# A change to a kernel

A Trainium2 kernel in Tile. Each change is traced through the code before it is run; then its result is given, and at the end why.

## The inputs

From the reference program:

~~~python
D_MODEL = 1024
BATCH = 1
SEQ = 256
DEPTH = 2
N_BRANCHES = 4
BRANCH_WIDTH = D_MODEL // N_BRANCHES
MOBA_HEADS = 4
MOBA_HEAD_DIM = BRANCH_WIDTH // MOBA_HEADS
MOBA_BLOCK = 256
MOBA_TOPK = 3
Q_BLOCK = 128
CONV_WIDTH = 3
POOL_WINDOWS = (2, 4, 8, 16)
POOL_GROUP = BRANCH_WIDTH // len(POOL_WINDOWS)
DIFF_HEADS = 4
DIFF_V_DIM = BRANCH_WIDTH // DIFF_HEADS
DIFF_QK_DIM = DIFF_V_DIM // 2
REL_BUCKETS = 32
REL_MAX_DIST = 128
N_ATTN_HEADS = MOBA_HEADS + DIFF_HEADS
N_MIX_SLICES = 10
W_IN_WIDTH = N_MIX_SLICES * BRANCH_WIDTH + N_BRANCHES * D_MODEL
D_FF_DENSE = 2816
N_EXPERTS = 8
TOP_K_EXPERTS = 2
D_FF_EXPERT = 3584
N_DENSE = (DEPTH + 1) // 2
N_MOE = DEPTH // 2
RMS_EPS = 1e-6
SUBLN_EPS = 1e-5
NEG_INF = -1e30
kernel_name = "hybrid_moba_conv_pool_diffattn_moe"
_drawn_inputs = setup_inputs
def setup_inputs(seed: int = 0) -> dict:
    key = jax.random.key(seed)
    ks = jax.random.split(key, 20)
    def nrm(k, shape, scale):
        return jax.random.normal(k, shape, jnp.float32) * scale
    return {
        "x": nrm(ks[0], (BATCH, SEQ, D_MODEL), 1.0),
        "bias_table": nrm(ks[1], (REL_BUCKETS, N_ATTN_HEADS), 0.5),
        "mix_norm_g": 1.0 + nrm(ks[2], (DEPTH, D_MODEL), 0.05),
        "w_in": nrm(ks[3], (DEPTH, D_MODEL, W_IN_WIDTH), D_MODEL ** -0.5),
        "conv_w": nrm(ks[4], (DEPTH, CONV_WIDTH, BRANCH_WIDTH), CONV_WIDTH ** -0.5),
        "pool_w": nrm(ks[5], (DEPTH, len(POOL_WINDOWS), POOL_GROUP, POOL_GROUP), POOL_GROUP ** -0.5),
        "pool_scale": 1.0 + nrm(ks[6], (DEPTH, BRANCH_WIDTH), 0.1),
        "diff_lambda": nrm(ks[7], (DEPTH, 4, DIFF_QK_DIM), 0.1),
        "diff_subln_g": 1.0 + nrm(ks[8], (DEPTH, DIFF_V_DIM), 0.05),
        "branch_proj": nrm(ks[9], (DEPTH, N_BRANCHES, BRANCH_WIDTH, D_MODEL), BRANCH_WIDTH ** -0.5),
        "w_out": nrm(ks[10], (DEPTH, D_MODEL, D_MODEL), D_MODEL ** -0.5),
        "ffn_norm_g": 1.0 + nrm(ks[11], (DEPTH, D_MODEL), 0.05),
        "dense_w1": nrm(ks[12], (N_DENSE, D_MODEL, D_FF_DENSE), D_MODEL ** -0.5),
        "dense_w3": nrm(ks[13], (N_DENSE, D_MODEL, D_FF_DENSE), D_MODEL ** -0.5),
        "dense_w2": nrm(ks[14], (N_DENSE, D_FF_DENSE, D_MODEL), D_FF_DENSE ** -0.5),
        "moe_router": nrm(ks[15], (N_MOE, D_MODEL, N_EXPERTS), D_MODEL ** -0.5),
        "moe_w1": nrm(ks[16], (N_MOE, N_EXPERTS, D_MODEL, D_FF_EXPERT), D_MODEL ** -0.5),
        "moe_w3": nrm(ks[17], (N_MOE, N_EXPERTS, D_MODEL, D_FF_EXPERT), D_MODEL ** -0.5),
        "moe_w2": nrm(ks[18], (N_MOE, N_EXPERTS, D_FF_EXPERT, D_MODEL), D_FF_EXPERT ** -0.5),
        "final_norm_g": 1.0 + nrm(ks[19], (D_MODEL,), 0.05),
    }
def setup_inputs(seed=0):
    import zlib
    import numpy as np
    out = dict(_drawn_inputs(seed))
    spreads = {}
    factors = {}
    for name, (base, spread) in spreads.items():
        noise = np.random.default_rng([zlib.crc32(name.encode()), seed]).standard_normal(out[name].shape)
        drawn = base * np.exp(spread * noise) if base else spread * noise
        out[name] = __import__('jax').numpy.asarray(drawn.astype(out[name].dtype))
    for name, factor in factors.items():
        out[name] = (out[name] * factor).astype(out[name].dtype)
    return out
~~~

## The kernel

This version passes the check below. Parts that the changes do not touch are left out, as marked.

~~~python
import math
from contextlib import ExitStack
import numpy as np
import concourse.bass as bass
import concourse.tile as tile
from concourse import mybir
F32 = mybir.dt.float32
F32R = mybir.dt.float32r
BF16 = mybir.dt.bfloat16
I32 = mybir.dt.int32
U32 = mybir.dt.uint32
AF = mybir.ActivationFunctionType
# ... lines 13 to 16 left out
P = 128
D = 1024
S = 256
KC = D // P
NT = S // P
DEPTH = 2
BW = 256
FF = 2816
NE = 8
# ... lines 26 to 34 left out
WARM = 36
RAW_BUFS = 3
SPLIT_BUFS = 3
RAW2_BUFS = 8
FINE = 20
# ... lines 40 to 57 left out
def _buckets():
# ... lines 59 to 63 left out
    oh = np.zeros((NBUCKET + 1, EXT), np.float32)
    for m in range(EXT):
        dist = 255 - m
# ... lines 67 to 74 stand in the diff
        self.nsplit = 0
        self.ntake = 0
    def load(self, n=1):
        for _ in range(n):
            if self.nraw == len(self.specs):
                return
            ap = self.specs[self.nraw]
            pool, tag = self.raws[self.nraw % len(self.raws)]
# ... lines 83 to 89 stand in the diff
            self.nraw += 1
    def start(self, parts):
        t, a = self.made[self.nsplit]
        hi = self.sp.tile([P, 2048], F32R, name="whi", tag="whi")
        lo = self.sp.tile([P, 2048], F32R, name="wlo", tag="wlo")
        n = 2048 // parts
        self.open = t, a, hi, lo, [slice(q * n, (q + 1) * n) for q in range(parts)]
    def high(self, q):
        t, a, hi, lo, cols = self.open
        self.nc.scalar.copy(out=hi[:, cols[q]], in_=t[:, cols[q]])
    def low(self, q):
        t, a, hi, lo, cols = self.open
        self.nc.vector.tensor_sub(lo[:, cols[q]], t[:, cols[q]], hi[:, cols[q]])
    def done(self):
        t, a, hi, lo, cols = self.open
        self.open = None
        self.made[self.nsplit] = (hi.rearrange("p (a b) -> p a b", a=a), lo.rearrange("p (a b) -> p a b", a=a))
        self.nsplit += 1
        self.load(self.nsplit + len(self.raws) - self.nraw)
# ... lines 109 to 115 stand in the diff
        if self.open is None:
            return
        for q in range(len(self.open[4])):
            self.low(q)
        self.done()
    def split(self, parts=1):
        self.begin(parts)
        self.finish()
    def ahead(self, n, parts=1):
        while self.nsplit < min(self.ntake + n, len(self.specs)):
            self.split(parts)
    def take(self, look=2, parts=1):
        self.ahead(1 + look, parts)
        r = self.made[self.ntake]
        self.made[self.ntake] = None
        self.ntake += 1
        return r
def trunk(tc, x, bias_table, mix_norm_g, w_in, conv_w, pool_w, pool_scale, diff_lambda, diff_subln_g,
          branch_proj, w_out, ffn_norm_g, dense_w1, dense_w3, dense_w2, moe_router, moe_w1, moe_w3,
          moe_w2, final_norm_g, identity, consts, mconsts, onehot, out):
    nc = tc.nc
    ctx = ExitStack()
    with ctx:
        ctx.enter_context(tc.manual_schedule())
        cp = ctx.enter_context(tc.tile_pool(name="cp", bufs=1))
# ... lines 141 to 144 left out
        rawp = ctx.enter_context(tc.tile_pool(name="rawp", bufs=RAW_BUFS))
        spl = ctx.enter_context(tc.tile_pool(name="spl", bufs=SPLIT_BUFS))
        np_ = ctx.enter_context(tc.tile_pool(name="np", bufs=2))
        hp = ctx.enter_context(tc.tile_pool(name="hp", bufs=1))
        sm = ctx.enter_context(tc.tile_pool(name="sm", bufs=4))
        def wk(name="wk"):
            return ps.tile([P, 512], F32, name=name, tag="wk")
# ... lines 152 to 154 left out
        def mm3(o, lhs, rhs, first, last):
            mm(o, lhsT=lhs[0], rhs=rhs[0], start=first, stop=False)
            mm(o, lhsT=lhs[0], rhs=rhs[1], start=False, stop=False)
            mm(o, lhsT=lhs[1], rhs=rhs[0], start=False, stop=last)
# ... lines 159 to 166 stand in the diff
        mix_cols = {n: i * BW for i, n in enumerate(["qa", "ka", "va", "xb", "bb", "cb", "pc", "qd", "kd", "vd"])}
        branch_order = (2, 1, 0, 3)
        specs = []
        for l in range(DEPTH):
            specs += [win_spec(l, mix_cols[n]) for n in mix_names]
            for b in branch_order:
                gates = [win_spec(l, 10 * BW + b * D + j * 256) for j in range(4)]
                proj = [branch_proj[l, b].rearrange("(k p) n -> p k n", p=P)]
                specs += proj + gates if b == branch_order[-1] else gates + proj
            wo = w_out[l].rearrange("(k p) n -> p k n", p=P)
            specs += [wo[:, 4 * k:4 * k + 4, n * 512:(n + 1) * 512] for n in range(2) for k in range(2)]
            if l % 2 == 0:
                j = l // 2
                up = [[w[j].rearrange("(k p) n -> p k n", p=P)[:, :, u * 256:(u + 1) * 256] for u in range(FF // 256)]
                      for w in (dense_w1, dense_w3)]
                dn = [dense_w2[j, u * 256:(u + 1) * 256, :].rearrange("(k p) n -> p k n", p=P) for u in range(FF // 256)]
                for u in range(FF // 256 + 1):
                    if u < FF // 256:
# ... lines 185 to 191 stand in the diff
        onesb = cp.tile([P, P], BF16, name="onesb")
# ... lines 193 to 200 stand in the diff
        nc.sync.dma_start(out=vrow[32:40, :], in_=final_norm_g.rearrange("(k p) -> k p", p=P))
        st.load(RAW_BUFS)
# ... lines 203 to 207 left out
        rt = cp.tile([P, KC, NE], F32, name="rt")
# ... lines 209 to 225 left out
        upperb = cp.tile([P, P], BF16, name="upperb")
# ... lines 227 to 231 left out
        sg = cp.tile([P, DEPTH], F32, name="sg")
        neglam = cp.tile([P, DEPTH], F32, name="neglam")
        bias = pre.tile([P, 8, S], F32, name="bias")
        def new_ss():
            return sm.tile([P, 2], F32, name="ss", tag="ss")
        def split_pair(pool, shape, tag, bufs=None):
            return (pool.tile(shape, F32R, name=tag + "h", tag=tag + "h", bufs=bufs),
                    pool.tile(shape, F32R, name=tag + "l", tag=tag + "l", bufs=bufs))
        def keep_warm(n):
            pt = wk("kw")
            for _ in range(n):
                mm(pt[:, 0:P], lhsT=onesb, rhs=onesb, start=True, stop=True)
        def spread(row, pt):
            for k in range(4):
                mm(pt[:, k * P:(k + 1) * P], lhsT=ident[0:40, row + k:row + k + 1].to_broadcast([40, P]), rhs=vrow,
                   start=True, stop=True)
        def sumsq(t, n, ss, guard=True):
            junk = np_.tile([P, 512], BF16, name="junk", tag="junk", bufs=1)
            nc.scalar.activation(out=junk, in_=xs[:, t, n * 512:(n + 1) * 512], func=AF.Square,
                                 accum_out=ss[:, n:n + 1])
            if n == 0 and guard:
                add_eps(ss)
        def add_eps(ss):
            nc.vector.tensor_scalar_add(ss[:, 0:1], ss[:, 0:1], D * RMS_EPS)
        def rstd(ss, r=None):
            v = sm.tile([P, 1], F32, name="v", tag="v")
            nc.vector.tensor_scalar(out=v, in0=ss[:, 1:2], scalar1=ss[:, 0:1], scalar2=1.0 / D, op0=ALU.add,
                                    op1=ALU.mult)
            if r is None:
                r = sm.tile([P, 1], F32, name="r", tag="r")
# ... lines 262 to 271 stand in the diff
                c = slice((4 * b + k) * P, (4 * b + k + 1) * P)
                mm(pt[:, k * P:(k + 1) * P], lhsT=xs[:, t, c], rhs=dg, start=True, stop=True)
            return pt
        def residual(t, n, pt):
            o = xs[:, t, n * 512:(n + 1) * 512]
            nc.vector.tensor_add(o, o, pt)
        class Norm:
            def __init__(self, row, tag):
                self.row = row
                self.hT = split_pair(hp, [P, KC, S], tag)
                self.ss = [new_ss() for _ in range(NT)]
                self.dg = [None] * NT
                self.h = {}
            def part(self, t, n):
# ... lines 286 to 293 stand in the diff
                pt = norm_rows(t, self.dg[t], b)
                g = vecs[:, self.row + 4 * b:self.row + 4 * b + 4].unsqueeze(2).to_broadcast([P, 4, P])
                h = pre.tile([P, 4, P], F32, name="h32", tag="h32", bufs=4)
                nc.vector.tensor_mul(h, pt.rearrange("p (k t) -> p k t", k=4), g)
                copy_act(self.hT[0][self.part_of(t, b)], h)
                self.h[t, b] = h
# ... lines 300 to 335 stand in the diff
            ext = mx.tile([8, EXT], F32, name="ext", tag="lg", bufs=2)
            nc.vector.tensor_copy(out=ext, in_=pe_[0:8, 0:EXT])
            scr = dp.tile([8, EXT], F32, name="scr")
            nc.gpsimd.dma_start(out=scr, in_=ext)
            hk = mx.tile([P, 8, S], F32, name="hk", tag="mg")
# ... lines 341 to 343 left out
        def setup_bias2(hk):
            for q in range(4):
                pb = wk("pb")
                mm(pb, lhsT=cmx[:, M_J:M_J + P], rhs=hk[:, 2 * q:2 * q + 2, :], start=True, stop=True)
                nc.vector.tensor_copy(out=bias[:, 2 * q:2 * q + 2, :], in_=pb.rearrange("p (h s) -> p h s", h=2))
        def setup_lam(mx):
            pv = wk("pv")
            nc.tensor.transpose(pv[:, 0:18], vrow2, ident[0:18, 0:18])
# ... lines 352 to 356 left out
            nc.vector.tensor_mul(rt, rt, vecs[:, r0:r0 + 8].unsqueeze(2).to_broadcast([P, KC, NE]))
            pr = mx.tile([P, DEPTH, 2, 32], F32, name="pr", tag="lg", bufs=2)
            nc.vector.tensor_mul(pr, dl[:, :, 0:4:2, :], dl[:, :, 1:4:2, :])
            sl = sm.tile([P, DEPTH, 2], F32, name="sl", tag="sl", bufs=1)
            nc.vector.tensor_reduce(out=sl, in_=pr, axis=AX.X, op=ALU.add)
            el = sm.tile([P, DEPTH, 2], F32, name="el", tag="el", bufs=1)
            nc.scalar.activation(out=el, in_=sl, func=AF.Exp)
# ... lines 364 to 380 stand in the diff
                for t in range(NT):
                    for k in range(KC):
                        c = slice(t * P, (t + 1) * P)
                        mm3(pt[:, t * BW:(t + 1) * BW], (hT[0][:, k, c], hT[1][:, k, c]),
                            (w[0][:, k, :], w[1][:, k, :]), k == 0, k == KC - 1)
                return pt
            u = {}
            y = [None] * 4
            def scores(q, k, os_, kk, c, h):
                maps = len(os_)
# ... lines 391 to 393 left out
                lgs, pts, out_ = [], [], []
                cols = ((0, P, P), (P, P + S, 0))
                for o in os_:
# ... lines 397 to 399 left out
                    pts.append(pt)
                for m in range(maps):
                    lg = mx.tile([P, P + S], F32, name="lg", tag="lg", bufs=2)
                    for t, (c0, c1, b0) in enumerate(cols):
                        nc.vector.tensor_tensor_reduce(out=lg[:, c0:c1], in0=pts[m][:, c0:c1], in1=bias[:, h, b0:S],
                                                       scale=-1.0, scalar=3.0e38, op0=ALU.add, op1=ALU.min,
                                                       accum_out=nm[:, m, t:t + 1])
                    lgs.append(lg)
                for m in range(maps):
                    p = mx.tile([P, P + S], F32, name="p", tag="p", bufs=3)
                    for t, (c0, c1, b0) in enumerate(cols):
                        nc.scalar.activation(out=p[:, c0:c1], in_=lgs[m][:, c0:c1], func=AF.Exp, scale=-1.0,
                                             bias=nm[:, m, t:t + 1], accum_out=sx[:, m, t:t + 1])
                    out_.append(p)
                return out_, rs, sx
            def transposed(p):
                pt = acc("tp")
                nc.tensor.transpose(pt[:, 0:P], p[:, 0:P], ident)
# ... lines 418 to 480 left out
                    on = mx.tile([P, 512], F32, name="on", tag="s2")
# ... lines 482 to 516 left out
            def pool_mm():
# ... lines 518 to 523 left out
                y[2] = split_pair(mx, [P, 2, S], "yc")
# ... lines 525 to 530 left out
            def conv():
                cv = mx.tile([P, 2, S], F32, name="cv", tag="t2", bufs=5)
# ... lines 533 to 536 left out
                        nc.vector.scalar_tensor_tensor(out=cv[:, c, :], in0=upad[:, c, i:i + S], scalar=w[i],
                                                       in1=cv[:, c, :], op0=ALU.mult, op1=ALU.add)
                u["cv"] = cv
            side = []
            def step():
                now = side.pop(0) if side else []
                st.begin()
                rest = [f() for f in now[:1] if f is not None]
                st.finish()
                for f in rest + now[1:]:
                    if f is not None:
                        f()
                st.ahead(3)
            a_steps = []
            for i in range(6):
                s = []
                s.append((lambda h=i: a_S(h)) if i < 4 else None)
                if 0 <= i - 1 < 4:
                    s.append(lambda h=i - 1: a_T(h))
                if 0 <= i - 2 < 4:
                    s.append(lambda h=i - 2: a_V(h))
                a_steps.append(s)
            d_steps = []
            for i in range(6):
                s = []
                s.append((lambda h=i: d_S(h)) if i < 4 else None)
                if 0 <= i - 1 < 4:
                    s.append(lambda h=i - 1: d_T(h))
                if 0 <= i - 2 < 4:
                    s.append(lambda h=i - 2: d_V(h))
# ... lines 567 to 581 stand in the diff
                        after.append(pool_sums)
                    elif name == "cb":
                        nc.vector.tensor_mul(upad[:, :, 2:], p3, u["xb"])
                        after.append(conv)
                    elif name == "bb":
                        cv = u["cv"]
                        nc.vector.tensor_mul(cv, p3, cv)
                        y[1] = split_pair(mx, [P, 2, S], "yb")
                        copy_act(y[1][0], cv)
                        nc.vector.tensor_sub(y[1][1], cv, y[1][0])
                        after.append(pool_mm)
                    else:
                        u[name] = mx.tile([P, 2, S], F32, name=name, tag=name)
                        sc = {"qa": 64 ** -0.5, "qd": 32 ** -0.5}.get(name, 1.0)
                        nc.scalar.activation(out=u[name], in_=p3, func=AF.Copy, scale=sc)
                if l == 0 and name == "va":
                    hk[0] = setup_bias(mx, oh)
                    after.append(lambda: setup_lam(mx))
                if l == 0 and name == "vd":
                    setup_bias2(hk[0])
                step()
                for f in after:
                    f()
                if name == ("vd" if l == 0 else "kd"):
                    side += a_steps
                if name == "vd":
                    side += d_steps
            mg = mx.tile([P, KC, S], F32, name="mg", tag="mg")
            def branch(b, w, j):
                pt = wk("bp")
                for g in range(2):
                    c = slice((2 * j + g) * P, (2 * j + g + 1) * P)
                    for k in range(2):
                        mm3(pt[:, g * S:(g + 1) * S], (w[0][:, k, c], w[1][:, k, c]),
                            (y[b][0][:, k, :], y[b][1][:, k, :]), k == 0, k == 1)
                return pt
            def gate():
                w = st.take(0)
                pt = proj_T(w)
                g = mx.tile([P, 512], F32, name="tg", tag="t2", bufs=5)
# ... lines 622 to 625 left out
            for bi, b in enumerate(branch_order[:-1]):
                tg = []
                for j in range(4):
                    tg.append(gate())
                    step()
                w = st.take(0)
# ... lines 632 to 638 left out
                step()
# ... lines 640 to 643 left out
            for j in range(4):
                pt = branch(b, w, j)
                o = mx.tile([P, 512], F32, name="pj", tag="t2", bufs=5)
                copy_act(o, pt)
                pj.append(o)
            step()
            mT = split_pair(hp, [P, KC, S], mtag)
            def merged(j):
                dst, hi, lo = mg_at(mg, j), mg_at(mT[0], j), mg_at(mT[1], j)
# ... lines 653 to 655 left out
            for j in range(4):
# ... lines 657 to 660 left out
                if j < 3:
                    step()
                merged(j)
            step()
            return mT
        def out_proj(mT, nxt, early):
            def block(pt, w2, t, ks):
                c = slice(t * P, (t + 1) * P)
                for k in ks:
                    w = w2[k // 4]
                    mm3(pt, (mT[0][:, k, c], mT[1][:, k, c]), (w[0][:, k % 4, :], w[1][:, k % 4, :]),
                        k == 0, k == KC - 1)
            hooks = []
            for n in range(2):
                w2 = [st.take(0), st.take(0)]
# ... lines 676 to 681 stand in the diff
                        block(pt, w2, t, (k,))
# ... lines 683 to 690 stand in the diff
                        st.ahead(1)
                    if n == 0 and t == 1:
# ... lines 693 to 710 stand in the diff
                f = slice(n * 512, (n + 1) * 512)
                gp = gT[i]
                for k in range(2):
# ... lines 714 to 724 stand in the diff
                copy_act(gf[0], sl)
                nc.vector.tensor_sub(gf[1], sl, gf[0])
                gT[i] = gp
                st.ahead(3)
                if 0 < i < NU - 1:
                    w = st.take(0)
                    for t in range(NT):
                        for n in range(2):
                            down(i - 1, w, t, n)
                    st.ahead(3)
            wl = [st.take(0), st.take(0)]
            for n in range(2):
                for q in range(2):
# ... lines 738 to 753 stand in the diff
                self.hn = hp.tile([P, NT, D], F32, name="hn", tag=tag + "h")
                self.ss = [new_ss() for _ in range(NT)]
                one = dict(bufs=1)
                self.r = sm.tile([P, NT], F32, name="rr", tag="rr", **one)
                self.lp = sm.tile([P, NT, NE], F32, name="lp", tag="lp", **one)
                self.lg = sm.tile([P, NT, NE], F32, name="lgr", tag="lgr", **one)
                self.m8 = sm.tile([P, NT, 8], F32, name="m8", tag="m8", **one)
                self.i8 = sm.tile([P, NT, 8], U32, name="i8", tag="i8", **one)
                self.fi = sm.tile([P, NT, 2], F32, name="fi", tag="fi", **one)
                self.oh = [sm.tile([P, NT, NE], F32, name=f"oh{q}", tag=f"oh{q}", **one) for q in range(2)]
                self.mkb = sm.tile([P, NT, NE], BF16, name="mkb", tag="mkb", **one)
                self.po = sm.tile([P, NT, NE], F32, name="po", tag="po", **one)
                self.sel = None
            def rows(self, t, ns=range(2)):
                for n in ns:
                    f = slice(n * 512, (n + 1) * 512)
                    nc.vector.scalar_tensor_tensor(out=self.hn[:, t, f], in0=xs[:, t, f], scalar=self.r[:, t:t + 1],
                                                   in1=self.gb[n], op0=ALU.mult, op1=ALU.mult)
            def turn(self, t, n):
                pt = wk("xt")
                for k in range(4):
                    c = slice((4 * n + k) * P, (4 * n + k + 1) * P)
                    nc.tensor.transpose(pt[:, k * P:(k + 1) * P], xs[:, t, c], ident)
                xT = self.mp.tile([P, 4, P], F32, name="xT", tag="g", bufs=2)
                for q in range(2):
                    copy_act(xT[:, 2 * q:2 * q + 2, :], pt[:, q * S:(q + 1) * S].rearrange("p (k t) -> p k t", k=2))
                self.xT = xT
            def logits(self, t, n, row=None):
                pl = wk("pl")
# ... lines 783 to 816 left out
            def part(self, t, n):
                sumsq(t, n, self.ss[t])
                if n == 0:
                    if t == NT - 1:
                        nc.vector.tensor_mul(self.hn[:, t, 0:512], xs[:, t, 0:512], self.gb[0])
                    return [(2, lambda: self.turn(t, 0)), (4, lambda: self.logits(t, 0))]
                rstd(self.ss[t], self.r[:, t:t + 1])
                def settle():
                    self.choose(t)
                    self.rows(t)
                def position():
                    self.place(t, (0,))
                    self.placed(t)
                    self.select((0, 1), 0, range(t, t + 1))
                return [(2, lambda: self.turn(t, 1)), (4, lambda: self.logits(t, 1)), (5, settle), (7, position)]
            def gather(self, ga, b, t):
# ... lines 833 to 849 stand in the diff
                rstd(self.ss[t], self.r[:, t:t + 1])
                self.gather(ga, 1, 0)
                self.logits(t, 1, True)
                nc.scalar.activation(out=self.hn[:, t, f], in_=self.hn[:, t, f], func=AF.Copy, scale=self.r[:, t:t + 1])
                for q in range(2, 4):
                    mst.high(q)
                self.place(t, (0,))
                self.gather(ga, 2, 0)
                self.choose(t)
                self.place(t, (1,))
                self.gather(ga, 3, 0)
                self.placed(t)
                self.select((0, 1), 0, range(t, t + 1))
                for q in range(2, 4):
                    mst.low(q)
                mst.done()
                for b in range(4):
                    self.gather(ga, b, t)
        def moe(l, mp, xtag, mst, route):
# ... lines 869 to 873 left out
            gt = s_("gt", [P, NT, NE])
# ... lines 875 to 917 left out
            def up(xg, q):
                pt = wk("up")
                c = slice(q * P, (q + 1) * P)
                for z in range(2):
                    w = mst.take()
                    for k in range(4):
                        kk = 4 * z + k
                        mm3(pt, (xg[z][:, 0, k, c], xg[z][:, 1, k, c]), (w[0][:, k, :], w[1][:, k, :]),
                            kk == 0, kk == KC - 1)
                return pt
# ... lines 928 to 932 left out
            def g_T(g):
# ... lines 934 to 936 left out
                gp = split_pair(mp, [P, 512], "gT", bufs=2)
# ... lines 938 to 940 left out
            def down(yp, gp, i, w, z, ns=range(2)):
                for k in range(2):
                    q = 2 * z + k
                    c = slice(q * P, (q + 1) * P)
                    for n in ns:
                        f = slice(n * 512, (n + 1) * 512)
                        mm3(yp[n], (gp[0][:, c], gp[1][:, c]), (w[0][:, k, f], w[1][:, k, f]),
                            i == 0 and q == 0, i == NB - 1 and q == 3)
# ... lines 949 to 971 left out
            for e in range(NE):
                for i in range(NB):
                    if i == 0:
                        yps[e] = [acc("y0"), acc("y1")]
                    pa = up(xg, e % 2)
                    if e == 0 and i == 2:
                        gates()
                    if prev is not None:
                        gp = g_T(prev[2])
                    pb = up(xg, e % 2)
# ... lines 982 to 1031 left out
                            t_ = mst.raws[0][0].tile([P, 2048], F32, name="raw", tag="raw")
# ... lines 1033 to 1046 left out
                        t_ = mst.raws[0][0].tile([P, 2048], F32, name="raw", tag="raw")
# ... lines 1048 to 1073 left out
            ss = [new_ss() for _ in range(NT)]
# ... lines 1075 to 1096 left out
            copy_act(y1, yp[1])
            for t in range(NT):
                sumsq(t, 0, ss[t], False)
            for t in range(NT):
                nc.vector.tensor_mul(xt[:, t, 0:512], xs[:, t, 0:512], gb[0])
            for t in range(NT):
                add_eps(ss[t])
            sc = []
            for t in range(NT):
                pt = wk("sc")
                mm(pt, lhsT=sT[e][:, t, :].bitcast(F32), rhs=y1, start=True, stop=True)
                sc.append(pt)
            rs = []
            for t in range(NT):
                o = xs[:, t, 512:1024]
                nc.vector.scalar_tensor_tensor(out=o, in0=sc[t], scalar=gt[:, t, e:e + 1], in1=o,
                                               op0=ALU.mult, op1=ALU.add)
                sumsq(t, 1, ss[t])
            for t in range(NT):
                rs.append(rstd(ss[t]))
            for t in range(NT):
                nc.scalar.activation(out=xt[:, t, 0:512], in_=xt[:, t, 0:512], func=AF.Copy, scale=rs[t])
                nc.vector.scalar_tensor_tensor(out=xt[:, t, 512:1024], in0=xs[:, t, 512:1024], scalar=rs[t],
                                               in1=gb[1], op0=ALU.mult, op1=ALU.mult)
                for n in range(2):
                    f = slice(n * 512, (n + 1) * 512)
                    nc.sync.dma_start(out=out[0, t * P:(t + 1) * P, f], in_=xt[:, t, f])
        hk = [None]
        tags = ("hA", "hB")
# ... lines 1126 to 1140 stand in the diff
                      tc.tile_pool(name="mp", bufs=1) as mp):
                    gb = []
                    for n in range(2):
                        pt = wk("gb")
                        spread(16 + 8 * l + 4 * n, pt)
                        gb.append(mp.tile([P, 512], F32, name="gb", tag=("gTh", "gTl")[n], bufs=2))
                        copy_act(gb[n], pt)
                    msp = []
                    NB = FE // 512
                    work = [(e, i) for e in range(NE) for i in range(NB)]
                    for n in range(len(work) + 1):
                        if n < len(work):
                            e, i = work[n]
                            for w_ in (moe_w1, moe_w3):
                                wv = w_[j, e].rearrange("(k p) n -> p k n", p=P)
                                msp += [wv[:, 4 * z:4 * z + 4, i * 512:(i + 1) * 512] for z in range(2)]
                        if n > 0:
                            e, i = work[n - 1]
                            wv = moe_w2[j, e, i * 512:(i + 1) * 512, :].rearrange("(k p) n -> p k n", p=P)
                            if n == len(work):
# ... lines 1161 to 1167 stand in the diff
                    moe(l, mp, there, mst, route)
_INS = ["x", "bias_table", "mix_norm_g", "w_in", "conv_w", "pool_w", "pool_scale", "diff_lambda", "diff_subln_g",
        "branch_proj", "w_out", "ffn_norm_g", "dense_w1", "dense_w3", "dense_w2", "moe_router", "moe_w1", "moe_w3",
        "moe_w2", "final_norm_g"]
def kernel(**inputs):
# ... lines 1173 to 1176 left out
    named = [(n, np.ascontiguousarray(inputs[n])) for n in _INS] + [("identity", np.eye(P, dtype=np.float32)), ("consts", _consts()), ("mconsts", _mixer_consts()), ("onehot", _buckets())]
    for name, a in named:
        arrays[f"in_{name}_dram"] = a
        args.append(nc.dram_tensor(f"in_{name}_dram", a.shape, mybir.dt.from_np(a.dtype), kind="ExternalInput").ap())
    args.append(nc.dram_tensor("out_0_dram", (1, S, D), F32, kind="ExternalOutput").ap())
# ... lines 1182 to 1185 left out
~~~

## The check

Each version is built for the chip and then run in the instruction-level simulator with its race detector on. The run must end, and the outputs must be finite and agree with the reference within bounds. A version can fail by a data race, a semaphore race, a deadlock, NaN or inf, wrong values, a read of memory that it has not written, or a refusal by the build. The simulator fills memory that was never written with NaN and refuses most reads of bytes that still belong to an earlier tile. Tile gives a tile its slot at its first write; tiles of one tag take their slots in the order in which the code first writes them, while other ready work may be reordered; a deadlock over slots is found when the kernel is built.

## Change 1, to the kernel above

~~~diff
--- before.py
+++ after.py
@@ -67,8 +67,8 @@
         oh[b[dist] if dist >= 0 else NBUCKET, m] = 1.0
     return oh
 class Stream:
-    def __init__(self, nc, split_pool, specs, raws, fine=0):
-        self.nc, self.sp, self.specs, self.raws, self.fine = nc, split_pool, specs, raws, len(specs) - fine
+    def __init__(self, nc, split_pool, specs, raws, fine=()):
+        self.nc, self.sp, self.specs, self.raws, self.fine = nc, split_pool, specs, raws, fine
         self.made = []
         self.open = None
         self.nraw = 0
@@ -83,7 +83,7 @@
             a = ap.shape[1]
             t = pool.tile([P, 2048], F32, name="raw", tag=tag)
             tv = t.rearrange("p (a b) -> p a b", a=a)
-            step = 1 if self.nraw >= self.fine else a
+            step = max(1, a // 4) if self.nraw in self.fine else a
             for q in range(0, a, step):
                 self.nc.sync.dma_start(out=tv[:, q:q + step, :], in_=ap[:, q:q + step, :])
             self.made.append((t, a))
@@ -109,7 +109,7 @@
     def begin(self, parts=1):
         if self.open is not None or self.nsplit == len(self.specs):
             return
-        self.start(4 if self.nsplit >= self.fine else parts)
+        self.start(4 if self.nsplit in self.fine else parts)
         for q in range(len(self.open[4])):
             self.high(q)
     def finish(self):
@@ -159,8 +159,13 @@
         def copy_act(o, i):
             nc.scalar.copy(out=o, in_=i)
         xs = cp.tile([P, NT, D], F32, name="xs")
+        ident = cp.tile([P, P], F32, name="ident")
         for t in range(NT):
-            nc.sync.dma_start(out=xs[:, t, :], in_=x[0, t * P:(t + 1) * P, :])
+            for n in range(2):
+                f = slice(n * 512, (n + 1) * 512)
+                nc.sync.dma_start(out=xs[:, t, f], in_=x[0, t * P:(t + 1) * P, f])
+            if t == 0:
+                nc.sync.dma_start(out=ident, in_=identity)
         def win_spec(l, c0):
             return w_in[l].rearrange("(k p) n -> p k n", p=P)[:, :, c0:c0 + 256]
         mix_names = ["qa", "ka", "va", "qd", "kd", "vd", "pc", "xb", "cb", "bb"]
@@ -185,7 +190,7 @@
                         specs += [up[0][u], up[1][u]]
                     if u > 0:
                         specs.append(dn[u - 1])
-        st = Stream(nc, spl, specs, [(rawp, "raw")] * RAW_BUFS)
+        st = Stream(nc, spl, specs, [(rawp, "raw")] * RAW_BUFS, range(2))
         cst = cp.tile([P, NCONST], F32, name="cst")
         mhalf = cp.tile([P, 8], F32, name="mhalf")
         nc.vector.memset(mhalf, -0.5)
@@ -193,8 +198,6 @@
         nc.vector.memset(onesb, 1.0)
         warm = cp.tile([P, 8], F32, name="warm")
         nc.scalar.activation(out=warm, in_=mhalf, func=AF.Square)
-        ident = cp.tile([P, P], F32, name="ident")
-        nc.sync.dma_start(out=ident, in_=identity)
         vrow = cp.tile([40, P], F32, name="vrow")
         nc.sync.dma_start(out=vrow[0:16, :], in_=mix_norm_g.rearrange("l (k p) -> (l k) p", p=P))
         nc.sync.dma_start(out=vrow[16:32, :], in_=ffn_norm_g.rearrange("l (k p) -> (l k) p", p=P))
@@ -262,10 +265,11 @@
             nc.gpsimd.tensor_tensor(out=r, in0=v, in1=mhalf[:, 0:1], op=ALU.pow)
             return r
         def norm_head(ss):
-            r = rstd(ss)
+            return diag(rstd(ss))
+        def diag(r):
             dg = pre.tile([P, P], F32, name="dg", tag="dg", bufs=2)
             nc.vector.tensor_scalar_mul(dg, ident, r)
-            return r, dg
+            return dg
         def norm_rows(t, dg, b):
             pt = wk("pt")
             for k in range(4):
@@ -286,8 +290,8 @@
                 sumsq(t, n, self.ss[t])
                 if n == 0:
                     return []
-                self.dg[t] = norm_head(self.ss[t])[1]
-                return [(5, lambda: self.high(t, 0)), (6, lambda: self.high(t, 1))]
+                self.dg[t] = norm_head(self.ss[t])
+                return [(4, lambda: self.high(t, 0)), (5, lambda: self.high(t, 1)), (6, lambda: self.low(t, 0))]
             def part_of(self, t, b):
                 return slice(None), slice(4 * b, 4 * b + 4), slice(t * P, (t + 1) * P)
             def high(self, t, b):
@@ -300,36 +304,56 @@
             def low(self, t, b):
                 o = self.part_of(t, b)
                 nc.vector.tensor_sub(self.hT[1][o], self.h.pop((t, b)), self.hT[0][o])
-            def close(self, t, n, pt):
+            def close(self, t, n, pt, st):
                 residual(t, n, pt)
-                for b in range(2):
-                    self.low(0, b)
-                self.part(t, n)
-            def last(self, st):
-                t = NT - 1
-                keep_warm(WARM)
-                for b in range(2):
-                    self.high(t, b)
-                for b in range(2):
-                    self.low(t, b)
-                st.ahead(3)
+                self.low(0, 1)
+                for q in range(1, 4):
+                    st.high(q)
+                sumsq(t, n, self.ss[t])
+                st.low(0)
+                r = rstd(self.ss[t])
+                st.low(1)
+                self.dg[t] = diag(r)
+                for q in range(2, 4):
+                    st.low(q)
+                st.done()
+            def first(self, st, half):
+                w, pts = [], []
+                for i in range(2):
+                    w.append(st.take(0))
+                    pts.append(wk("fi"))
+                    half(pts[i], w[i], 0)
+                    if i == 0:
+                        for b in range(2):
+                            self.high(1, b)
+                        for b in range(2):
+                            self.low(1, b)
+                st.ahead(1)
+                for i in range(2):
+                    half(pts[i], w[i], 1)
+                return pts
         nxt = Norm(0, "hA")
         for t in range(NT):
             for n in range(2):
                 nxt.part(t, n)
-        keep_warm(64)
+        keep_warm(50)
         pv = wk("pv")
         nc.tensor.transpose(pv[:, 0:32], vrow[0:32, :], ident[0:32, 0:32])
         nc.vector.tensor_copy(out=vecs[:, 0:32], in_=pv[:, 0:32])
-        for b in range(2):
-            for t in range(NT):
-                nxt.high(t, b)
-            if b == 0:
-                st.begin(2)
-            for t in range(NT):
-                nxt.low(t, b)
-        st.finish()
-        st.ahead(3)
+        st.start(4)
+        st.high(0)
+        nxt.high(0, 0)
+        st.low(0)
+        nxt.low(0, 0)
+        st.high(1)
+        nxt.high(0, 1)
+        st.low(1)
+        nxt.low(0, 1)
+        for q in range(2, 4):
+            st.high(q)
+            st.low(q)
+        st.done()
+        st.split()
         def setup_bias(mx, oh):
             pe_ = wk("pe")
             mm(pe_[0:8, 0:EXT], lhsT=tab, rhs=oh, start=True, stop=True)
@@ -364,17 +388,23 @@
             for l in range(DEPTH):
                 nc.vector.scalar_tensor_tensor(out=neglam[:, l:l + 1], in0=el[:, l, 1:2], scalar=-LAM_INIT[l],
                                                in1=el[:, l, 0:1], op0=ALU.add, op1=ALU.subtract)
-        def mixer(l, mx, hT, mtag):
+        def rows_T(pt, w, hT, c0=0, c1=S):
+            if c1 - c0 == S:
+                order = [(g, k) for g in range(2) for k in range(KC)]
+            else:
+                order = [(g, k) for g in range(2) for k in range(KC)]
+            for g, k in order:
+                c = slice(g * P, (g + 1) * P)
+                mm3(pt[:, g * S + c0:g * S + c1], (w[0][:, k, c], w[1][:, k, c]),
+                    (hT[0][:, k, c0:c1], hT[1][:, k, c0:c1]), k == 0, k == KC - 1)
+        def mixer(l, mx, nxt, mtag):
+            hT = nxt.hT
             if l == 0:
                 oh = mx.tile([NBUCKET + 1, EXT], F32, name="oh", tag="lg", bufs=2)
                 small_loads(oh)
             def proj_T(w):
                 pt = wk("pj")
-                for g in range(2):
-                    for k in range(KC):
-                        c = slice(g * P, (g + 1) * P)
-                        mm3(pt[:, g * S:(g + 1) * S], (w[0][:, k, c], w[1][:, k, c]),
-                            (hT[0][:, k, :], hT[1][:, k, :]), k == 0, k == KC - 1)
+                rows_T(pt, w, hT)
                 return pt
             def proj_N(w):
                 pt = wk("pn")
@@ -567,15 +597,16 @@
                 d_steps.append(s)
             d_steps.append([d_N])
             d_steps.append([None, d_NT])
+            begun = nxt.first(st, lambda pt, w, t: rows_T(pt, w, hT, t * P, (t + 1) * P))
             for name in mix_names:
-                w = st.take(0)
+                w = None if begun else st.take(0)
                 after = []
                 if name in ("va", "vd"):
                     pt = proj_N(w)
                     u[name] = mx.tile([P, NT, BW], F32, name=name, tag=name)
                     copy_act(u[name].rearrange("p t c -> p (t c)"), pt)
                 else:
-                    pt = proj_T(w)
+                    pt = begun.pop(0) if begun else proj_T(w)
                     p3 = pt.rearrange("p (c s) -> p c s", c=2)
                     if name == "pc":
                         copy_act(ppad[:, :, 16:], p3)
@@ -676,6 +707,9 @@
                 for t in range(NT):
                     pt = acc("wo")
                     for k in range(KC):
+                        if n == 1 and t == 1 and k == 4:
+                            early.start(4)
+                            early.high(0)
                         for kk, f in hooks:
                             if kk == k:
                                 f()
@@ -683,8 +717,8 @@
                     if n == 0 and t == 1:
                         st.ahead(2)
                     if n == 1 and t == 1:
-                        nxt.close(t, n, pt)
-                        break
+                        nxt.close(t, n, pt, early)
+                        return
                     residual(t, n, pt)
                     hooks = nxt.part(t, n)
                     if n == 0 and t == 0:
@@ -693,18 +727,14 @@
                         early.begin()
                     if n == 1 and t == 0:
                         early.finish()
-            nxt.last(early)
-        def dense_ffn(fp, hT, nxt):
+        def dense_ffn(fp, now, nxt):
+            hT = now.hT
             NU = FF // 256
             ya = [[acc("ya") for n in range(2)] for t in range(NT)]
             gT = [None] * NU
             def up(w):
                 pt = wk("ab")
-                for g in range(2):
-                    c = slice(g * P, (g + 1) * P)
-                    for k in range(KC):
-                        mm3(pt[:, g * S:(g + 1) * S], (w[0][:, k, c], w[1][:, k, c]),
-                            (hT[0][:, k, :], hT[1][:, k, :]), k == 0, k == KC - 1)
+                rows_T(pt, w, hT)
                 return pt
             def down(i, w, t, n):
                 c = slice(t * P, (t + 1) * P)
@@ -714,11 +744,12 @@
                     mm3(ya[t][n], (gp[0][:, k, c], gp[1][:, k, c]), (w[0][:, k, f], w[1][:, k, f]),
                         i == 0 and k == 0, i == NU - 1 and k == 1)
             for i in range(NU):
-                pa = up(st.take(0))
+                begun = now.first(st, lambda pt, w, t: rows_T(pt, w, hT, t * P, (t + 1) * P)) if i == 0 else None
+                pa = begun[0] if begun else up(st.take(0))
                 sl = fp.tile([P, 512], F32, name="sl", tag="sl", bufs=2)
                 nc.scalar.activation(out=sl, in_=pa, func=AF.Silu)
                 st.ahead(3)
-                pb = up(st.take(0))
+                pb = begun[1] if begun else up(st.take(0))
                 nc.vector.tensor_mul(sl, sl, pb)
                 gp = split_pair(fp, [P, 2, S], "g", bufs=2)
                 gf = [z.rearrange("p c s -> p (c s)") for z in gp]
@@ -738,16 +769,18 @@
                     down(NU - 2 + q, wl[q], 0, n)
                 residual(0, n, ya[0][n])
                 nxt.part(0, n)
-            for q in range(2):
-                down(NU - 2 + q, wl[q], 1, 0)
+            for n in range(2):
+                down(NU - 2, wl[0], 1, n)
+            st.start(4)
+            st.high(0)
+            nxt.high(0, 0)
+            down(NU - 1, wl[1], 1, 0)
             residual(1, 0, ya[1][0])
             nxt.part(1, 0)
-            down(NU - 2, wl[0], 1, 1)
-            nxt.high(0, 0)
             nxt.high(0, 1)
+            nxt.low(0, 0)
             down(NU - 1, wl[1], 1, 1)
-            nxt.close(1, 1, ya[1][1])
-            nxt.last(st)
+            nxt.close(1, 1, ya[1][1], st)
         class Route:
             def __init__(self, l, mp, gb, tag):
                 self.mp, self.gb = mp, gb
@@ -833,17 +866,13 @@
                 for k in (2 * b, 2 * b + 1):
                     mm(ga[b][:, (k % 2) * S:(k % 2 + 1) * S], lhsT=self.hn[:, t, k * P:(k + 1) * P],
                        rhs=self.sel[:, t, :, :], start=t == 0 and k % 2 == 0, stop=t == NT - 1 and k % 2 == 1)
-            def close(self, t, n, pt):
-                self.pt = pt
-            def last(self, mst):
-                t = NT - 1
+            def close(self, t, n, pt, mst):
                 f = slice(0, 512)
                 self.ga = ga = [acc("ga") for _ in range(4)]
-                mst.start(4)
-                residual(t, 1, self.pt)
-                for q in range(2):
-                    mst.high(q)
-                    mst.low(q)
+                residual(t, 1, pt)
+                mst.low(0)
+                mst.high(1)
+                mst.low(1)
                 self.gather(ga, 0, 0)
                 sumsq(t, 1, self.ss[t])
                 self.turn(t, 1)
@@ -1126,15 +1155,14 @@
         for l in range(DEPTH):
             here, there = tags[l % 2], tags[1 - l % 2]
             with tc.tile_pool(name=f"mx{l}", bufs=1) as mx:
-                mT = mixer(l, mx, nxt.hT, there)
+                mT = mixer(l, mx, nxt, there)
             j = l // 2
             if l % 2 == 0:
                 with tc.tile_pool(name=f"fp{l}", bufs=1) as fp:
-                    nxt = Norm(16 + 8 * l, here)
-                    out_proj(mT, nxt, st)
-                    hT = nxt.hT
+                    now = Norm(16 + 8 * l, here)
+                    out_proj(mT, now, st)
                     nxt = Norm(8 * (l + 1), there)
-                    dense_ffn(fp, hT, nxt)
+                    dense_ffn(fp, now, nxt)
             else:
                 prec.close()
                 with (tc.tile_pool(name="raw2", bufs=RAW2_BUFS, reuse_waits="tile") as raw2,
@@ -1161,7 +1189,8 @@
                                 msp += [wv[:, :, z * 512:(z + 1) * 512] for z in range(2)]
                             else:
                                 msp += [wv[:, 2 * z:2 * z + 2, :] for z in range(2)]
-                    mst = Stream(nc, spl, msp, [(raw2, "raw")] * RAW2_BUFS + [(hp, here + "l")] + [(rawp, "raw")] * RAW_BUFS, FINE)
+                    mst = Stream(nc, spl, msp, [(raw2, "raw")] * RAW2_BUFS + [(hp, here + "l")] + [(rawp, "raw")] * RAW_BUFS,
+                                 range(len(msp) - FINE, len(msp)))
                     mst.load(len(mst.raws))
                     route = Route(l, mp, gb, here)
                     out_proj(mT, route, mst)
~~~

### Trace

1. The hunks in order.
 - `Stream.fine` becomes a container of indices. Fine loads use `step = max(1, a // 4)`, and `begin` tests membership.
 - `xs` loads as four half-row DMAs. `ident` moves up between them.
 - `st` gets `range(2)`.
 - `norm_head` splits into `diag`, tag `dg`, two buffers.
 - `Norm.part` hooks sit at 4, 5 and 6. `Norm.close` takes the stream, and `Norm.first` replaces `last`.
 - The start-up splits are written by quarter, followed by `st.split()`.
 - `rows_T` writes PSUM column halves.
 - `mixer` and `dense_ffn` use `first`.
 - `out_proj` calls `early.start(4)` at n=1, t=1, k=4.
 - The tail of `dense_ffn` is reordered, and `Route.close` absorbs `last`.
 - `mst` gets `range(len(msp) - FINE, len(msp))`.

2. Fine loads. The first two specs have a=8, so step is 2 and four DMAs cover 0..8. For the `mst` tail, a=4 gives step 1 and a=2 gives `max(1, 0)` = 1, as before. Every row of `tv` is written. No printed line outside the diff reads `fine`; left-out lines are not guessed at.

3. `ident` is now created and loaded before `diag` or any transpose reads it. The four `xs` pieces cover t=0,1 and columns 0..1024. Nothing is left unwritten.

4. Start-up. `st.load(RAW_BUFS)` fills `made[0..2]`. `st.start(4)`, `high` and `low` over q=0..3, then `done()` give nsplit=1; `st.split()` gives 2. The `nxt.high(0, b)` calls follow the write of `vecs[:, 0:32]`. The rows of t=1 are left to `first`, which calls `high(1, b)` and `low(1, b)` before `half(pts[i], w[i], 1)`. `dg` for t=0 and t=1 fits two buffers, and four `h32` tiles fit `bufs=4`.

5. Do half-bank groups break accumulation? In `rows_T` k is the inner loop, so each group (g, c0:c1) runs k=0..7 with `start` at k=0 and `stop` at 7 before the next starts. The Trainium skill's PSUM page says `first_mm` clears written-bits over the bank but keeps data, and harm needs two open groups in one bank × quadrant. Groups here are never open together: g=0 and g=1 of the first half finish before the second half begins. Columns 0:128, 256:384, 128:256 and 384:512 fill all 512. Closed.

6. `out_proj`, `early.start(4)`. `whi`/`wlo` have three slots each. Number the splits wo0 s0, wo1 s1, wo2 s2, wo3 s0, X1 s1, X2 s2. X2 needs wo2's slot. At t=1 its last readers are k=0..3, all coded before the k==4 start. `early.finish()` at n=1, t=0 set `open` to None, so nothing is overwritten. `close` does `high(1..3)`, `low(0..3)`, `done()`. In `Route.close`, `low(0)`, `high(1)` and `low(1)` precede the retained `high(2..3)`, `low(2..3)`, `done()`. All quarters are written.

7. Row 0's parts. After n=1, t=0 the hooks run `high(0,0)`, `high(0,1)` and `low(0,0)` at k=4,5,6; `close` runs `low(0,1)`. `self.dg[1]` is set there by `diag(r)`; `first` uses it. `ss[:,0]` came from `part(1,0)`. Each piece of `hT` is written once before it is read.

8. Tail of `dense_ffn`. After i=10, `st.ahead(3)` holds dn9, dn10 and qa. The two takes leave qa. `st.start(4)` for ka needs dn9's slot. `down(NU - 2, ...)` has been coded for t=0 and both n of t=1 before it, so the slot can be freed. `nxt.high(0,0)`, `high(0,1)`, `low(0,0)`, then `low(0,1)` in `close` are complete. `ya` groups are separate tiles.

9. `first` in `dense_ffn`: X1 and X2 are taken, `ahead(1)` makes a third in wo3's slot, and both halves are coded before `st.ahead(3)` wants the slots of X1 and X2. `pre` is still open, since `prec.close()` comes only after the l=1 mixer. PSUM holds two `fi` tiles plus one or two `pt`; the `wk` count is left out.

10. The mixer's slot count. On entry ntake=0, nsplit=2; `first` gives ntake=2, nsplit=3. The qa step: `begin` makes index 3, `ahead(3)` makes index 4, nsplit=5. The ka step takes nothing, yet `step()` calls `st.begin()` unconditionally, so index 5 starts while va, qd and kd (2, 3, 4) fill all three slots. nsplit is then ntake+4, where the old code kept +3, and this persists through the mixer. Does this form a cycle?

11. Index 5's `high` on ScalarE waits for va's matmuls, coded later. Those matmuls need va's finished split, `hT` and a `wk` slot. The qa and ka evacuations precede the blocked copy. TensorE can therefore run va, release the slot and free ScalarE. The order of first writes within the tag is unchanged. At va, `setup_bias` sits before the step, and the next projection needs no result behind the blocked copy.

12. Side steps: a cycle needs a matmul coded after `begin` that reads something ScalarE or VectorE makes in that same step. The S, T, V staging puts each stage a step later. The bodies of `a_T`, `a_V`, `d_T` and `pool_mm` are left out. At a `branch` weight, the prior step's copy waits until all four `branch(b, w, j)` matmuls are done, whose evacuations stand behind it. That takes four `wk` banks at once; `ya` keeps four accumulator banks of eight, so four is the most available. The count is not printed. This is tight, but no printed line closes a cycle.

13. At the mixer's end the surplus is wo0..wo3. wo3's split waits for wo0's matmuls, which need `mT`, and `merged(3)` is coded before that step. `out_proj`'s `ahead` calls then become no-ops, and step 6 stands unchanged.

14. Weighing: data coverage, accumulation and slots at the moved starts all close. The riskiest new access is index 5's split in the ka step, one slot beyond SPLIT_BUFS. It is released by `pt = proj_N(w)` for va, which depends on nothing behind it. A slot deadlock in left-out bodies remains the main danger. The forecast is a pass, with deadlock the alternative.

Verdict before the run: it passes the check (chance of passing: 58 in 100).

### Result

The version deadlocked.

~~~text
DeadlockException: Deadlock detected!
Tile whi_6651 (needed by I-6653, InstTensorCopy from kernel.py::99) is waiting for a slot of tag 'whi' (without tag= or offset=, a tile's tag is its name) of pool 'spl' (bufs=3); all of that tag's slots are held by whi_6470, whi_6531, whi_6590.
Tile raw_6699 (needed by I-6700, InstDMACopy from kernel.py::88) is waiting for a slot of tag 'raw' (without tag= or offset=, a tile's tag is its name) of pool 'rawp' (bufs=3); all of that tag's slots are held by raw_6474, raw_6695, raw_6697.
If the tiles on a line above must be live at the same time, raise bufs= for their tag or give some of them another tag.
  line 1211, in kernel: with tile.TileContext(nc) as tc:
~~~

## Trying a fix

Layer 1's `out_proj` is stuck. `whi_6470`, `whi_6531` and `whi_6590` are wo0, wo1 and wo2; `whi_6651` is wo3. `raw_6474` is wo3's raw tile; `raw_6699`, the last load of `mst`, merely waits for it. Step 10 counted the surplus; step 13 missed the cycle. wo0 is read until n=0, t=1, k=3, but at k=2 of that block the hook `turn(0, 0)` transposes `xs` after `residual(0, 0, pt)`. That residual stands behind wo3's `low` on VectorE, which needs `whi_6651`, hence wo0's slot. Layer 0's `Norm.part` gives no hook there. The change lets the ka step begin a split although `first` has already taken both weights. The step must stop at three splits ahead; guarding it there keeps `first` intact.

~~~diff
--- before.py
+++ after.py
@@ -571,5 +571,6 @@
             def step():
                 now = side.pop(0) if side else []
-                st.begin()
+                if st.nsplit < st.ntake + 3:
+                    st.begin()
                 rest = [f() for f in now[:1] if f is not None]
                 st.finish()
~~~

The qa step still reaches five splits with two taken; the ka step now adds none, and each later take admits one. The mixer should end with wo0 to wo2 split, so wo3 waits for `st.ahead(2)`, coded after wo0's last reader. `finish` returns when nothing is open. The left-out takes are likely one per step. The remaining risk is a fault in the rewritten code, `Route.close` included, which the deadlock hid; a pass is likelier. Chance of passing: 80 in 100.

The patched version passed the check.

The run confirms that holding `step()` to three splits ahead removes the deadlock and that `Route.close` passes the check; the patched version was not run on a chip. The patch cures the fault for the check and gives up only the fourth split ahead, which the ka step had added and the later steps kept. The loop over `mix_names` could instead skip that one `begin`. `raw_6699` belongs to the last load of the first `mst.load(len(mst.raws))`, not "the last load of `mst`". That the left-out takes come one per step was a guess.

## Why change 1 failed

The rule comes from the code: under `tc.manual_schedule()` with `bufs=SPLIT_BUFS`, a split beyond the pool's slots may be begun only where neither the releasing matmul nor TensorE work coded before it needs work queued behind that split on ScalarE or VectorE. The first kernel entered the mixer with nsplit=3 and stayed at ntake+3, so wo3 was left to `st.ahead(2)`, after wo0's last reader.

On a chip. The build stops while the instructions are being ordered, so no program exists and nothing reaches a chip.

The trace in hindsight. Step 13 went wrong in its conclusion that "step 6 stands unchanged." It correctly placed wo3's split behind wo0's matmuls, but assumed those matmuls need only `mT`. It did not walk `out_proj` at n=0, t=1, where `for kk, f in hooks` runs before `block(pt, w2, t, (k,))`.

Step 7 followed only Norm's hooks; `Route.part` has its own, and layer 1 uses those.

Step 12's test was also too narrow: it asked only for results made "in that same step", while anything later on ScalarE or VectorE is blocked too. Step 10 counted the surplus correctly, and step 11's release through va holds. Step 12 also wrote that "no printed line closes a cycle", and step 14 placed the main danger in left-out bodies, while the cycle runs through printed lines.

To carry over. When a prefetch count rises above the number of the pool's slots, follow the blocked split to the end of the stream in each consumer, and check that neither the releasing matmul nor TensorE work coded before it, hooks included, needs a result queued behind that split.
